# A change to a kernel

A Trainium2 kernel in Tile. Each change is traced through the code before it is run; then its result is given, and at the end why.

## The inputs

From the reference program:

~~~python
D_MODEL = 2048
BATCH = 1
SEQ = 512
DEPTH = 1
GMLP_WIDTH = 1024
GMLP_GROUPS = 8
GMLP_GROUP_DIM = GMLP_WIDTH // GMLP_GROUPS
CHUNK = 128
ATTN_HEADS = 8
HEAD_DIM = 128
ATTN_WIDTH = ATTN_HEADS * HEAD_DIM
Q_LORA_RANK = 512
IDX_HEADS = 16
IDX_HEAD_DIM = 64
IDX_ROPE_DIM = 32
INDEX_TOPK = 256
QUERY_BLOCK = 128
ROPE_THETA = 10000.0
FFN_HIDDEN = -(-8 * D_MODEL // (3 * 256)) * 256
N_MOD = 6
NORM_EPS = 1e-6
COL_UV = 0
COL_QLAT = COL_UV + 2 * GMLP_WIDTH
COL_K = COL_QLAT + Q_LORA_RANK
COL_V = COL_K + ATTN_WIDTH
COL_KIDX = COL_V + ATTN_WIDTH
COL_IDXW = COL_KIDX + IDX_HEAD_DIM
COL_GATE = COL_IDXW + IDX_HEADS
IN_COLS = COL_GATE + 2 * D_MODEL
kernel_name = "hybrid_gmlp_dsa_gated_block"
_drawn_inputs = setup_inputs
def setup_inputs(seed: int = 0) -> dict:
    key = jax.random.key(seed)
    ks = iter(jax.random.split(key, 32))
    f32 = jnp.float32
    def nrm(shape, scale):
        return jax.random.normal(next(ks), shape, f32) * scale
    def gain(shape):
        return 1.0 + 0.1 * jax.random.normal(next(ks), shape, f32)
    L = DEPTH
    return {
        "x": nrm((BATCH, SEQ, D_MODEL), 1.0),
        "c": nrm((BATCH, D_MODEL), 1.0),
        "w_mod": nrm((L, D_MODEL, N_MOD * D_MODEL), 0.5 * D_MODEL ** -0.5),
        "b_mod": nrm((L, N_MOD * D_MODEL), 0.01),
        "g_pre_mix": gain((L, D_MODEL)),
        "g_post_mix": gain((L, D_MODEL)),
        "w_in": nrm((L, D_MODEL, IN_COLS), D_MODEL ** -0.5),
        "gmlp_ln_g": gain((L, GMLP_WIDTH)),
        "gmlp_ln_b": nrm((L, GMLP_WIDTH), 0.02),
        "gmlp_w_s": nrm((L, GMLP_GROUPS, CHUNK, CHUNK), CHUNK ** -0.5),
        "gmlp_b_s": gain((L, GMLP_GROUPS, CHUNK)),
        "q_lat_norm_g": gain((L, Q_LORA_RANK)),
        "w_q_up": nrm((L, Q_LORA_RANK, ATTN_WIDTH), Q_LORA_RANK ** -0.5),
        "w_qidx_up": nrm((L, Q_LORA_RANK, IDX_HEADS * IDX_HEAD_DIM), Q_LORA_RANK ** -0.5),
        "kidx_ln_g": gain((L, IDX_HEAD_DIM)),
        "kidx_ln_b": nrm((L, IDX_HEAD_DIM), 0.02),
        "w_proj_a": nrm((L, GMLP_WIDTH, D_MODEL), GMLP_WIDTH ** -0.5),
        "w_proj_b": nrm((L, ATTN_WIDTH, D_MODEL), ATTN_WIDTH ** -0.5),
        "w_out": nrm((L, D_MODEL, D_MODEL), D_MODEL ** -0.5),
        "g_pre_ffn": gain((L, D_MODEL)),
        "g_post_ffn": gain((L, D_MODEL)),
        "w_ffn_gate": nrm((L, D_MODEL, FFN_HIDDEN), D_MODEL ** -0.5),
        "w_ffn_up": nrm((L, D_MODEL, FFN_HIDDEN), D_MODEL ** -0.5),
        "w_ffn_down": nrm((L, FFN_HIDDEN, D_MODEL), FFN_HIDDEN ** -0.5),
    }
def setup_inputs(seed=0):
    import zlib
    import numpy as np
    out = dict(_drawn_inputs(seed))
    spreads = {}
    factors = {'b_mod': 3.15,
     'gmlp_ln_b': 21.95,
     'q_lat_norm_g': 2.831,
     'kidx_ln_g': 3.442,
     'kidx_ln_b': 8.0,
     'gmlp_ln_g': 2.705}
    for name, (base, spread) in spreads.items():
        noise = np.random.default_rng([zlib.crc32(name.encode()), seed]).standard_normal(out[name].shape)
        drawn = base * np.exp(spread * noise) if base else spread * noise
        out[name] = __import__('jax').numpy.asarray(drawn.astype(out[name].dtype))
    for name, factor in factors.items():
        out[name] = (out[name] * factor).astype(out[name].dtype)
    return out
~~~

## The kernel

This version passes the check below. Parts that the changes do not touch are left out, as marked.

~~~python
from contextlib import ExitStack
import numpy as np
import concourse.bass as bass
import concourse.tile as tile
from concourse import mybir
from concourse.masks import make_identity
F32 = mybir.dt.float32
F32R = mybir.dt.float32r
I32 = mybir.dt.int32
AF = mybir.ActivationFunctionType
ALU = mybir.AluOpType
AX = mybir.AxisListType
P = 128
S = 512
D = 2048
KD = D // P
FF = 5632
KF = FF // P
H = 8
HI = 16
HT = 256
EPS = 1e-6
FILL = -3.3e38
MARK = -3.4028e38
NEG = -1e30
DMA_AHEAD = 4
SPLIT_AHEAD = 2
FILL_UNITS = 4
KA = 6
PREP_RATE = 0.6
MODS_M = 12
EV_SLACK = 0.0
PE_SLACK = 0.3
V_GPM, V_GOM, V_GPF, V_GOF, V_QG, V_LG, V_LB, N_VEC = 0, 16, 32, 48, 64, 68, 76, 84
class Side:
    def __init__(self, name, gen):
        self.name, self.gen, self.hold, self.ready, self.done = name, gen, 0, 0.0, False
        self.kind, self.arg = "ev", 0.0
        self.advance()
    def advance(self):
        try:
            self.kind, self.arg = next(self.gen)
        except StopIteration:
            self.done = True
class Step:
    def __init__(self, src, mm, n=1024, dur=5.2, post=None, pre=None, cost=0.0):
        self.src, self.mm, self.n, self.dur, self.post, self.pre, self.cost = src, mm, n, dur, post, pre, cost
def build(tc, a, out):
    nc = tc.nc
    with ExitStack() as ctx:
        ctx.enter_context(tc.manual_schedule())
        body(ctx, tc, nc, a, out)
def body(ctx, tc, nc, a, out):
    PSUM = bass.MemoryType.PSUM
    sy, gq = nc.sync, nc.gpsimd
    def tt(o, x, y, op):
        nc.vector.tensor_tensor(out=o, in0=x, in1=y, op=op)
    def ts(o, x, s1, op0, s2=None, op1=None):
        kw = {} if op1 is None else {"op1": op1}
        nc.vector.tensor_scalar(out=o, in0=x, scalar1=s1, scalar2=s2, op0=op0, **kw)
    def stt(o, x, s, y, op0, op1, **kw):
        nc.vector.scalar_tensor_tensor(out=o, in0=x, scalar=s, in1=y, op0=op0, op1=op1, **kw)
    def act(o, x, f, **kw):
        nc.scalar.activation(o, x, f, **kw)
    def f32(t):
        return t.bitcast(F32)
    def split(src, h, l):
        nc.scalar.copy(h, src)
        tt(l, src, f32(h), ALU.subtract)
    def pool(name, side="left", **kw):
        return tc.alloc_tile_pool(name=name, bufs=1, side=side, **kw)
    const = ctx.enter_context(tc.tile_pool(name="const", bufs=1))
    wp = ctx.enter_context(tc.tile_pool(name="wp", bufs=1))
    pp = ctx.enter_context(tc.tile_pool(name="pp", bufs=1, space=PSUM))
    drp = ctx.enter_context(tc.tile_pool(name="drp", bufs=1, space=bass.MemoryType.DRAM))
    def ps_mm(name="ps"):
        return pp.tile([P, 512], F32, name=name, tag="mm", bufs=4)
    def ps_aux(name="pa"):
        return pp.tile([P, 512], F32, name=name, tag="aux", bufs=4)
    def banks(name):
        return [ps_mm(name) if i < 4 else ps_aux(name) for i in range(8)]
    plan = []
    side = []
    loaded, parts = {}, {}
    now = {"pe": 0.0, "ve": 0.0}
    def start(name, gen):
        side.append(Side(name, gen))
        side[-1].ready = max(now["ve"], now["pe"]) + 1.0
        side.sort(key=lambda s: s.name in ("mods", "index"))
    def drain(*names):
        for s in list(side):
            while s.name in names and not s.done:
                if s.kind == "ev":
                    now["ve"] += s.arg
                if s.kind == "pe":
                    s.hold = s.arg[1] if isinstance(s.arg, tuple) else s.arg
                if s.kind == "wait":
                    for o in side:
                        if o is not s and not o.done:
                            now["ve"] += o.arg if o.kind == "ev" else 0.0
                            o.hold = o.arg[1] if isinstance(o.arg, tuple) else o.hold
                            o.advance()
                s.advance()
        side[:] = [s for s in side if not s.done]
    def load(i):
        if i < len(plan) and i not in loaded:
            st = plan[i]
            raw = wp.tile([P, 1024], F32, name="wraw", tag="wraw", bufs=3)
            sy.dma_start(raw[:, :st.n], st.src)
            loaded[i] = raw
    def divide(i):
        if i < len(plan) and i not in parts:
            st, raw = plan[i], loaded[i]
            h = wp.tile([P, 1024], F32R, name="wh", tag="wh", bufs=3)
            l = wp.tile([P, 1024], F32R, name="wl", tag="wl", bufs=3)
            split(raw[:, :st.n], h[:, :st.n], l[:, :st.n])
            parts[i] = (h, l)
# ... lines 118 to 155 left out
    def mm3(ps, wh, wl, xh, xl, first, last):
        nc.tensor.matmul(ps, wl, xh, start=first, stop=False)
        nc.tensor.matmul(ps, wh, xh, start=False, stop=False)
        nc.tensor.matmul(ps, wh, xl, start=False, stop=last)
    def nat3(ps, xh, xl, wh, wl, first, last):
        nc.tensor.matmul(ps, xl, wh, start=first, stop=False)
        nc.tensor.matmul(ps, xh, wh, start=False, stop=False)
        nc.tensor.matmul(ps, xh, wl, start=False, stop=last)
    ident = const.tile([P, P], F32, name="ident")
    make_identity(nc, ident)
    ones = const.tile([P, P], F32, name="ones")
    nc.vector.memset(ones, 1.0)
    eps = const.tile([P, 1], F32, name="eps")
    nc.vector.memset(eps, EPS)
    vec = const.tile([P, N_VEC], F32, name="vec")
    bmod = const.tile([P, 96], F32, name="bmod")
    macc = const.tile([P, 2, 96], F32, name="macc")
    mod = const.tile([P, 96], F32, name="mod")
    gsm = const.tile([P, KD], F32, name="gsm")
    gsf = const.tile([P, KD], F32, name="gsf")
    gg = const.tile([P, 32], F32, name="gg")
    q_d = drp.tile([H, P, S], F32, name="q_d")
    k_d = drp.tile([H, P, S], F32, name="k_d")
    kn_d = drp.tile([8, P, 512], F32, name="kn_d")
    v_d = drp.tile([H, P, 4, P], F32, name="v_d")
    qi_d = drp.tile([3, 4, P, 512], F32R, name="qi_d")
    x1_d = drp.tile([4, P, D], F32, name="x1_d")
    gg_d = drp.tile([32, P], F32, name="gg_d")
    xpool = pool("xpool")
    Xh = xpool.tile([P, 2, KD, HT], F32R, name="Xh")
    Xl = xpool.tile([P, 2, KD, HT], F32R, name="Xl")
    def two(t):
        return t.rearrange("p (a t) -> p a t", a=2)
    def xm(t, k):
        return t[:, :, k, :]
    def xs(t, k, tok):
        return t[:, tok // 2, k, (tok % 2) * P:(tok % 2) * P + P]
    def rstd_cols(acc, nt):
        pc = ps_aux("pc")
        for t in range(nt):
            nc.tensor.matmul(pc[:, t:t + 1], acc[:, t * P:(t + 1) * P], ones[:, 0:1], start=True, stop=True)
        return pc
    def rstd_of(pc, nt, n, pl):
        r = pl.tile([P, 4], F32, name="rs", tag="rs", bufs=1)
        act(r[:, :nt], pc[:, :nt], AF.Sqrt, bias=eps[:, 0:1], scale=1.0 / n)
        nc.vector.reciprocal(out=r[:, :nt], in_=r[:, :nt])
        return r
    def row_of(r, nt):
        pb = ps_aux("pb")
        for t in range(nt):
            nc.tensor.matmul(pb[:, t * P:(t + 1) * P], r[:, t:t + 1].to_broadcast([P, P]), ident, start=True, stop=True)
        return pb
    def rstd_row(acc, nt, n, pl):
        return row_of(rstd_of(rstd_cols(acc, nt), nt, n, pl), nt)
    class Mods:
        def __init__(self, name, side_, queue, bufs):
            self.pool, self.queue, self.bufs = pool(name, side_), queue, bufs
            self.cb = self.pool.tile([P, D], F32, name="cb")
            self.raw = {}
        def load(self, i):
            self.raw[i] = []
            for hf in range(2):
                w = self.pool.tile([P, 1024], F32, name="modw", tag="modw", bufs=self.bufs)
                self.queue.dma_start(w, a["w_mod"][i, :, hf * 1024:(hf + 1) * 1024])
                self.raw[i].append(w)
        def half(self, i, hf):
            w = self.raw[i][hf]
            stt(w, w, 1.0, self.cb[:, hf * 1024:(hf + 1) * 1024], ALU.mult, ALU.mult, accum_out=macc[:, hf, i:i + 1])
        def end(self, i):
            stt(mod[:, i:i + 1], macc[:, 0, i:i + 1], macc[:, 1, i:i + 1], bmod[:, i:i + 1], ALU.add, ALU.add)
        def gen(self, rows, cost=2.0):
            rows = list(rows)
            if rows:
                self.load(rows[0])
            for n, i in enumerate(rows):
                for hf in range(2):
                    yield "ev", cost
                    self.half(i, hf)
                self.end(i)
                if n + 1 < len(rows):
                    self.load(rows[n + 1])
    gp = pool("gp", "right")
    vg = gp.tile([P, 4, 1024], F32, name="vg")
    u = gp.tile([P, 8, S], F32, name="u")
    mods = Mods("mp", "left", sy, 4)
    stp = pool("stp")
    xt = [stp.tile([P, 4, S], F32, name=f"xt{g}") for g in range(4)]
# ... lines 243 to 250 left out
    def xk(k):
        return xt[k // 4][:, k % 4, :]
    xac = stp.tile([P, S], F32, name="xac")
    for k in range(KD):
        if k == 0:
            act(xac, xk(0), AF.Square)
        else:
            sq = stp.tile([P, S], F32, name="sq", tag="sq", bufs=2)
# ... lines 259 to 261 left out
    rx = stp.tile([P, S], F32, name="rx")
    nc.scalar.copy(rx, pb)
    def prep_a(k):
        mods.half(16 + k, 0)
        mods.half(16 + k, 1)
        mods.end(16 + k)
        mods.load(k)
        tt(xk(k), xk(k), rx, ALU.mult)
    def prep_b(k):
        mods.half(k, 0)
        mods.half(k, 1)
        mods.end(k)
        if k + 1 < KD:
            mods.load(17 + k)
        stt(gsm[:, k:k + 1], mod[:, 16 + k:17 + k], 1.0, vec[:, V_GPM + k:V_GPM + k + 1], ALU.add, ALU.mult)
        act(xk(k), xk(k), AF.Identity, bias=mod[:, k:k + 1], scale=gsm[:, k:k + 1])
        nc.scalar.copy(xm(Xh, k), two(xk(k)))
    def prep(k):
        if k == 0:
            prep_a(0)
        prep_b(k)
        if k + 1 < KD:
            prep_a(k + 1)
        tt(xm(Xl, k), two(xk(k)), f32(xm(Xh, k)), ALU.subtract)
    cur = {}
    def natural8(w, key, ks, first, last, post=None, pre=None):
        for k in ks:
            def mm(h, l, k=k):
                if k == first:
                    cur[key] = banks(key)
                for c in range(2):
                    for t in range(4):
                        nat3(cur[key][c * 4 + t], xs(Xh, k, t), xs(Xl, k, t), h[:, c * 512:(c + 1) * 512],
                             l[:, c * 512:(c + 1) * 512], k == first, k == last)
            plan.append(Step(a[w][k], mm, post=post if k == last else None,
                             pre=(lambda k=k: pre(k)) if pre else None))
    def feats8(w, key, ks, first, last, post=None, pre=None):
        for k in ks:
            def mm(h, l, k=k):
                if k == first:
                    cur[key] = banks(key)
                for m in range(8):
                    mm3(two(cur[key][m]), h[:, m * P:(m + 1) * P], l[:, m * P:(m + 1) * P], xm(Xh, k), xm(Xl, k),
                        k == first, k == last)
            plan.append(Step(a[w][k], mm, post=post if k == last else None,
                             pre=(lambda k=k: pre(k)) if pre else None))
    def natural4(src, key, nk, lhs, toks, done, pre=None):
        for kk in range(nk // 2):
            def mm(h, l, kk=kk):
                if kk == 0:
                    cur[key] = {t: ps_mm(key) for t in toks}
                for j in range(2):
                    k = 2 * kk + j
                    for t in toks:
                        xh, xl = lhs(k, t)
                        nat3(cur[key][t], xh, xl, h[:, j * 512:(j + 1) * 512], l[:, j * 512:(j + 1) * 512],
                             k == 0, k == nk - 1)
            end = kk == nk // 2 - 1
            plan.append(Step(src(kk), mm, dur=1.3 * len(toks), pre=pre if kk == 0 else None,
                             post=(lambda: done(cur[key])) if end else None))
    def ftile(src, ng, xh, xl, bank, done, m=P, n=S, pre=None):
        key = {}
        for g in range(ng):
            def mm(h, l, g=g):
                if g == 0:
                    key["ps"] = bank()
                o = two(key["ps"][:m]) if n == S else key["ps"][:m, :n]
                for j in range(8):
                    k = g * 8 + j
                    mm3(o, h[:, j * m:(j + 1) * m], l[:, j * m:(j + 1) * m], xh(k), xl(k), k == 0, k == ng * 8 - 1)
            plan.append(Step(src(g), mm, n=8 * m, dur=5.2 * n / S, pre=pre if g == 0 else None,
                             post=(lambda: done(key["ps"])) if g == ng - 1 else None))
    def hx(k):
        return xm(Xh, k)
    def lx(k):
        return xm(Xl, k)
    def xlhs(k, t):
        return xs(Xh, k, t), xs(Xl, k, t)
    prepared = {"n": 0, "f": 0.0}
    def prep_by(n):
        while prepared["n"] < min(n, KD):
            prep(prepared["n"])
            prepared["n"] += 1
            if prepared["n"] == KD:
                start("mods", mods.gen(range(32, 32 + MODS_M)))
    def prep_rate(k, n):
        prepared["f"] += n
        while prepared["f"] >= 1.0:
            prepared["f"] -= 1.0
            prep_by(prepared["n"] + 1)
        prep_by(k + 2)
    def gv_half():
        for i in range(8):
            nc.scalar.copy(vg[:, i % 4, (i // 4) * 512:(i // 4) * 512 + 512], cur["gps"][i])
    def u_half():
        for i in range(8):
            nc.scalar.copy(u[:, i, :], cur["ups"][i])
    gw = {}
    def rope(pl, dst, src, heads, half, c, s):
        x1, x2 = src[:, :, 0:half], src[:, :, half:2 * half]
        tm = [pl.tile([P, 256], F32, name=f"rt{i}", tag=f"rt{i}", bufs=1) for i in range(4)]
        t1, t2, t3, t4 = [t[:, :heads * half].rearrange("p (h d) -> p h d", d=half) for t in tm]
        tt(t1, x2, s, ALU.mult)
        tt(t3, x1, c, ALU.mult)
        tt(t2, x1, s, ALU.mult)
        tt(t4, x2, c, ALU.mult)
        tt(dst[:, :, 0:half], t3, t1, ALU.subtract)
        tt(dst[:, :, half:2 * half], t4, t2, ALU.add)
    def tables(pl, *names):
        t = {}
        for n in names:
            t[n] = pl.tile([P, 4, 64 if n[3] == "q" else 16], F32, name=n)
            gq.dma_start(t[n], a[n])
        return t
    def rope_q(pl, tab, dst, src, t):
        rope(pl, dst.rearrange("p (h d) -> p h d", d=P), src.rearrange("p (h d) -> p h d", d=P), 4, 64,
             tab["cosq"][:, t:t + 1, :].to_broadcast([P, 4, 64]), tab["sinq"][:, t:t + 1, :].to_broadcast([P, 4, 64]))
    kx = {}
    def k_out():
        stp.release()
        p = kx["p"] = pool("kxp")
        tab = tables(p, "cosq", "sinq")
        e = []
        for i in range(8):
            e.append(p.tile([P, 512], F32, name=f"kx{i}"))
# ... lines 387 to 390 left out
        def chain():
            for i in range(8):
                yield "ev", 2.2
                rope_q(p, tab, e[i], e[i], i % 4)
                gq.dma_start(kn_d[i], e[i])
        start("krope", chain())
        g = gw["p"] = pool("gw", "right")
        gw["bs"] = g.tile([P, 8, P], F32, name="bs")
        gw["ws"] = g.tile([P, 8, P], F32, name="ws")
        gw["trw"] = g.tile([P, P], F32, name="trw")
        gq.dma_start(gw["bs"], a["gmlp_b_s"].partition_broadcast(P))
        gq.dma_start(gw["ws"], a["gmlp_w_s"])
        gq.dma_start(gw["trw"], a["trw"])
    natural8("w_gv", "gps", range(KA), 0, KA - 1, gv_half, lambda k: prep_by(k + 2))
    feats8("w_u", "ups", range(KA), 0, KA - 1, u_half, lambda k: prep_rate(0, PREP_RATE))
    natural8("w_k", "kps", range(KD), 0, KD - 1, k_out, lambda k: prep_rate(k, PREP_RATE))
    def gv_end():
# ... lines 408 to 411 left out
        def ln():
            yield "ev", 2.0
            mk = g.tile([P, P], I32, name="mk")
            zero = g.tile([P, P], F32, name="zero")
# ... lines 416 to 419 left out
            mv = g.tile([P, 4, 2], F32, name="gmv")
            for t in range(4):
                act(vg[:, t, :], vg[:, t, :], AF.Gelu_apprx_tanh)
                yield "ev", 1.4
                st = g.tile([P, 2, 6], F32, name="gst", tag="gst", bufs=2)
# ... lines 425 to 427 left out
            sd = g.tile([P, 4], F32, name="gsd")
            rs = g.tile([P, 4], F32, name="grs")
# ... lines 430 to 437 left out
    def u_end():
        drain("ln", "mods", "krope")
        kx["p"].release()
        mods.pool.release()
        ya["p"] = pool("ya_p")
        ya["h"] = ya["p"].tile([P, 8, S], F32R, name="ya_h")
        ya["l"] = ya["p"].tile([P, 8, S], F32R, name="ya_l")
# ... lines 445 to 447 left out
        def sv():
            act(u[:, 0, :], u[:, 0, :], AF.Gelu_apprx_tanh)
            for w in range(8):
                yield "pe", 2
                sv = ps_aux("sv")
                for c in range(4):
                    nc.tensor.matmul(sv[:, c * P:(c + 1) * P], vg[:, c, w * P:(w + 1) * P], ws[:, w, :],
                                     start=True, stop=True)
                rw = ps_aux("rw")
# ... lines 457 to 460 left out
                t0 = g.tile([P, P], F32, name="t0", tag="t0", bufs=1)
                stt(t0, rw[:, :P], vec[:, V_LB + w:V_LB + w + 1], bs[:, w, :], ALU.mult, ALU.add)
                t1 = g.tile([P, 4, P], F32, name="t1", tag="t1", bufs=1)
                stt(t1, sv.rearrange("p (c t) -> p c t", t=P), vec[:, V_LG + w:V_LG + w + 1],
                    t0[:, None, :].to_broadcast([P, 4, P]), ALU.mult, ALU.add)
                t1 = t1.rearrange("p c t -> p (c t)")
                tt(t1, t1, u[:, w, :], ALU.mult)
                split(t1, ya["h"][:, w, :], ya["l"][:, w, :])
        start("sv", sv())
    natural8("w_gv", "gps2", range(KA, KD), KA, KD - 1, gv_end)
    feats8("w_u", "ups2", range(KA, KD), KA, KD - 1, u_end)
    ql = {}
    def ql_start():
        ql["g0"] = pool("gap0")
        ql["mg"] = [ql["g0"].tile([P, S], F32, name=f"mg{j}") for j in range(3)]
        p = ql["p"] = pool("qlp")
        ql["h"] = p.tile([P, 4, S], F32R, name="qlh")
        ql["l"] = p.tile([P, 4, S], F32R, name="qll")
        tp = ql["tp"] = pool("qtp", "right")
        ql["ac"] = tp.tile([P, S], F32, name="qac")
        ql["raw"] = ql["mg"][:3] + [tp.tile([P, S], F32, name="qraw")]
    def ql_done(m):
        def done(ps):
            raw = ql["raw"][m]
            nc.scalar.copy(raw, ps)
            if m == 0:
                act(ql["ac"], raw, AF.Square)
            else:
                sq = ql["tp"].tile([P, S], F32, name="qsq", tag="qsq", bufs=1)
                act(sq, raw, AF.Square)
                tt(ql["ac"], ql["ac"], sq, ALU.add)
            if m == 3:
                start("qln", qln())
        return done
    def qln():
        p = ql["tp"]
        yield "pe", 1
        pc = rstd_cols(ql["ac"], 4)
        yield "ev", 0.3
        r = rstd_of(pc, 4, 512, p)
        yield "pe", 1
        pb = row_of(r, 4)
        for m in range(4):
            yield "ev", 1.3
            raw = ql["raw"][m]
            stt(raw, raw, vec[:, V_QG + m:V_QG + m + 1], pb, ALU.mult, ALU.mult)
            nc.scalar.copy(ql["h"][:, m, :], raw)
            tt(ql["l"][:, m, :], raw, f32(ql["h"][:, m, :]), ALU.subtract)
    for m in range(4):
        ftile(lambda g, m=m: a["w_ql"][m, g], 2, hx, lx, ps_mm, ql_done(m), pre=ql_start if m == 0 else None)
    M = {}
    def m_start():
        drain("sv", "qln")
        ql["tp"].release()
        gw["p"].release()
        gp.release()
        b = M["bp"] = pool("bias_p", "right")
        M["bias"] = [b.tile([P, P * (i + 1)], F32, name=f"bias{i}") for i in range(4)]
        kk = M["kkp"] = pool("kkp", "right")
        M["tri"] = kk.tile([P, P], F32, name="tri")
        M["idxw"] = kk.tile([P, 4, HI], F32, name="idxw")
        M["kk_h"] = kk.tile([P, S], F32R, name="kk_h")
        M["kk_l"] = kk.tile([P, S], F32R, name="kk_l")
        p = M["p"] = pool("kvp")
        M.update(tables(p, "cosq", "sinq", "cosi", "sini"))
        gq.dma_start(M["tri"], a["tri"])
        for n in ("kidx_ln_g", "kidx_ln_b"):
            M[n] = p.tile([P, 64], F32, name=n)
            gq.dma_start(M[n], a[n].partition_broadcast(P))
    def to_heads(dst_d, c, t, ps):
        o = M["p"].tile([P, 512], F32, name="kT", tag="kT", bufs=2)
        nc.scalar.copy(o, ps)
        gq.dma_start(dst_d[c * 4:(c + 1) * 4, :, t * P:(t + 1) * P].rearrange("h p t -> p h t"),
                     o.rearrange("p (h t) -> p h t", t=P))
    def ki_done(ps):
        m_start()
        p = M["p"]
        kiT = p.tile([P, 512], F32, name="kiT", tag="krope", bufs=3)[:80]
        nc.scalar.copy(kiT, ps[:80])
        def chain():
            yield "pe", 1
            kin = ps_aux("kin")
            for t in range(4):
                nc.tensor.transpose(kin[:, t * P:t * P + 80], kiT[:, t * P:(t + 1) * P], ident[:80, :80])
            yield "ev", 3.5
            kv = kin.rearrange("p (t d) -> p t d", d=P)
            ts(M["idxw"], kv[:, :, 64:80], float(HI ** -0.5 * 64 ** -0.5), ALU.mult)
            mv = p.tile([P, 4, 2], F32, name="kmv")
            for t in range(4):
                st = p.tile([P, 6], F32, name="kst", tag="kst", bufs=2)
                nc.vector.bn_stats(out=st, in_=kv[:, t, 0:64])
                nc.vector.bn_aggr(out=mv[:, t, :], in_=st)
            sd = p.tile([P, 4], F32, name="ksd")
            rs = p.tile([P, 4], F32, name="krs")
            act(sd, mv[:, :, 1], AF.Sqrt, bias=eps[:, 0:1], scale=1.0)
            kn = p.tile([P, 512], F32, name="kn", tag="krope", bufs=3)[:, :256].rearrange("p (t d) -> p t d", d=64)
            for t in range(4):
                ts(kn[:, t, :], kv[:, t, 0:64], mv[:, t, 0:1], ALU.subtract)
            nc.vector.reciprocal(out=rs, in_=sd)
            for t in range(4):
                stt(kn[:, t, :], kn[:, t, :], rs[:, t:t + 1], M["kidx_ln_g"], ALU.mult, ALU.mult)
            tt(kn, kn, M["kidx_ln_b"][:, None, :].to_broadcast([P, 4, 64]), ALU.add)
            yield "ev", 4.0
            rope(p, kn, kn, 4, 16, M["cosi"], M["sini"])
            h = p.tile([P, 512], F32R, name="knh", tag="kT", bufs=2)[:, :256].rearrange("p (t d) -> p t d", d=64)
            nc.scalar.copy(h, kn)
            two_ = [p.tile([P, 512], F32, name=f"ks{i}", tag="kev", bufs=4).rearrange("p (t a d) -> p t a d", a=2, d=64)
                    for i in range(2)]
            for i in range(2):
                nc.scalar.copy(two_[0][:, :, i, :], f32(h))
            tt(two_[1][:, :, 0, :], kn, f32(h), ALU.subtract)
            nc.vector.tensor_copy(two_[1][:, :, 1, :], two_[1][:, :, 0, :])
            yield "pe", 2
            pt = [ps_aux("kt") for _ in range(2)]
            for i in range(2):
                for t in range(4):
                    nc.tensor.transpose(pt[i][:, t * P:(t + 1) * P], two_[i][:, t].rearrange("p a d -> p (a d)"), ident)
            yield "ev", 0.5
            nc.scalar.copy(M["kk_h"], pt[0])
            nc.scalar.copy(M["kk_l"], pt[1])
        def kt_chain():
            x = {}
            def fetch(i):
                if i < 8:
                    x[i] = p.tile([P, 512], F32, name="kn", tag="kn", bufs=2)
                    gq.dma_start(x[i], kn_d[i])
            fetch(0)
            for i in range(8):
                fetch(i + 1)
                yield "next", 0.0
                yield "pe", 1
                pt = ps_aux("kt")
                for hh in range(4):
                    nc.tensor.transpose(pt[:, hh * P:(hh + 1) * P], x[i][:, hh * P:(hh + 1) * P], ident)
                yield "ev", 0.1
                to_heads(k_d, i // 4, i % 4, pt)
        start("ki", chain())
        start("kt", kt_chain())
    ftile(lambda g: a["w_ki"][g], 2, hx, lx, ps_aux, ki_done, m=80)
    def evac(ps):
        out_ = {}
        for n, t in enumerate(ps):
            out_[t] = M["p"].tile([P, 512], F32, name="kev", tag="kev", bufs=4)
            nc.scalar.copy(out_[t], ps[t])
        return out_
    def rope_heads(dst_d, c, last=False):
        def done(ps):
            drain("rope")
            e = evac(ps)
            p = M["p"]
            def chain():
                for t0 in range(0, 4, 2):
                    rs = []
                    for t in range(t0, t0 + 2):
                        yield "ev", 2.2
                        x = p.tile([P, 512], F32, name="krope", tag="krope", bufs=3)
                        rope_q(p, M, x, e[t], t)
                        rs.append(x)
                    yield "pe", 2
                    pt = [ps_aux("pt") for _ in rs]
                    for x, q in zip(rs, pt):
                        for hh in range(4):
                            nc.tensor.transpose(q[:, hh * P:(hh + 1) * P], x[:, hh * P:(hh + 1) * P], ident)
                    yield "ev", 0.1
                    for t, q in zip(range(t0, t0 + 2), pt):
                        to_heads(dst_d, c, t, q)
            start("rope", chain())
            if last:
                start("after", g_start())
        return done
    def v_done(c):
        def done(ps):
            for t, e in evac(ps).items():
                gq.dma_start(v_d[c * 4:(c + 1) * 4, :, t, :].rearrange("h p d -> p h d"),
                             e.rearrange("p (h d) -> p h d", d=P))
        return done
    def qi_done(c):
        def done(ps):
            drain("rope")
            e = evac(ps)
            p = M["p"]
            def chain():
                for t in ps:
                    yield "ev", 2.2
                    ev = e[t].rearrange("p (h d) -> p h d", d=64)
                    rope(p, ev, ev, 8, 16, M["cosi"][:, t:t + 1, :].to_broadcast([P, 8, 16]),
                         M["sini"][:, t:t + 1, :].to_broadcast([P, 8, 16]))
                    qs = []
                    for g in range(2):
                        q = p.tile([P, 512], F32R, name="qs", tag="krope", bufs=3)
                        qs.append(q)
                        q = q.rearrange("p (h a d) -> p h a d", a=2, d=64)
                        nc.scalar.copy(q[:, :, 0, :], ev[:, g * 4:g * 4 + 4])
                        tt(q[:, :, 1, :], ev[:, g * 4:g * 4 + 4], f32(q[:, :, 0, :]), ALU.subtract)
                    yield "pe", 2
                    pt = [ps_aux("pt") for _ in range(2)]
                    for g in range(2):
                        for w in range(4):
                            nc.tensor.transpose(pt[g][:, w * P:(w + 1) * P],
                                                f32(qs[g][:, w * P:(w + 1) * P]), ident)
                    yield "ev", 0.1
                    for g in range(2):
                        o = p.tile([P, 512], F32R, name="qiT", tag="kT", bufs=2)
                        nc.scalar.copy(o, pt[g])
                        gq.dma_start(qi_d[t - 1, c * 2 + g], o)
                M[f"qi{c}"] = True
            start("rope", chain())
            if c == 0:
                start("index", index())
        return done
    def qlhs(k, t):
        return ql["h"][:, k, t * P:(t + 1) * P], ql["l"][:, k, t * P:(t + 1) * P]
    def index():
        def me():
            return [s for s in side if s.name == "index"][0]
        bias, tri = M["bias"], M["tri"]
        ix = M["ixp"] = pool("ixp", "right")
        nc.vector.tensor_copy(bias[0], tri)
        low = ix.tile([P, P], F32, name="low")
        ts(low, tri, FILL / NEG, ALU.mult)
        m8 = ix.tile([P, 4, 8], F32, name="m8")
        todo = [(i, c * 2 + g) for c in range(2) for i in (3, 2, 1) for g in range(2)]
        gran = {}
        def fetch(n):
            if n < len(todo) and n not in gran and f"qi{todo[n][1] // 2}" in M:
                i, g = todo[n]
                gran[n] = ix.tile([P, 512], F32R, name="qT", tag="qT", bufs=2)
                gq.dma_start(gran[n], qi_d[i - 1, g])
        for c in range(2):
            while f"qi{c}" not in M:
                yield "wait", 0.0
            for n, i in enumerate((3, 2, 1)):
                w, acc = P * (i + 1), bias[i]
                h = 0
                while h < 8:
                    for f in range(2):
                        fetch(c * 6 + n * 2 + h // 4 + f)
                    yield "pe", (1, min(4, 8 - h))
                    pl = []
# ... lines 700 to 707 left out
                    for q in pl:
                        rl = ix.tile([P, S], F32, name="rl", tag="rl", bufs=3)
                        act(rl[:, :w], q[:, :w], AF.Relu)
                        sc = M["idxw"][:, i, c * 8 + h:c * 8 + h + 1]
                        if c == 0 and h == 0:
                            ts(acc, rl[:, :w], sc, ALU.mult)
                        else:
# ... lines 715 to 726 left out
        M["indexed"] = True
    def chunk(w, c, nk, lhs, toks, done, pre=None):
        natural4(lambda kk: a[w][c, kk], f"{w}{c}", nk, lhs, toks, done, pre)
    G = {}
    def g_start():
        yield "ev", 0.0
        while any(s.name in ("rope", "kt") and not s.done for s in side):
            yield "wait", 0.0
        M["p"].release()
        ql["p"].release()
        G["gap"] = pool("gap")
        ql["mg"] += [G["gap"].tile([P, S], F32, name=f"mg{j}") for j in range(3, 13)]
        G["ybp"] = pool("ybp")
        G["yb"] = G["ybp"].tile([P, 8, S], F32, name="yb")
        while "indexed" not in M:
            yield "wait", 0.0
        M["ixp"].release()
        M["kkp"].release()
        yield from attention()
        G["atp"].release()
        M["bp"].release()
        g2 = G["g2"] = pool("mgp2", "right")
        ql["mg"] += [g2.tile([P, S], F32, name=f"mg{j}") for j in range(13, KD)]
        G["mods"] = Mods("mp2", "right", gq, 4)
        gq.dma_start(G["mods"].cb, a["c"].partition_broadcast(P))
        start("mods", G["mods"].gen(range(32 + MODS_M, 96)))
    def attention():
        at = G["atp"] = pool("atp", "right")
        bias = M["bias"]
        units = [(h, pr) for h in range(H) for pr in ((0, 3), (1, 2))]
        hd, soft, trans, yps = {}, {}, {}, {}
        def fetch(h):
            if h < H:
                t = [at.tile([P, S], F32, name=n, tag=n, bufs=2) for n in ("qh", "kh", "vh")]
                gq.dma_start(t[0], q_d[h])
                gq.dma_start(t[1], k_d[h])
                gq.dma_start(t[2].rearrange("p (t d) -> p t d", d=P), v_d[h])
                hd[h] = t
        def parts_(pr):
            return [(pr[0], 0), (pr[1], P * (pr[0] + 1))]
        def values(n):
            h, pr = units[n]
            if pr[0] == 0:
                yps[h] = ps_mm("yp")
            pT, vh = trans.pop(n), hd[h][2]
            for i, o in parts_(pr):
                for w in range(i + 1):
                    nc.tensor.matmul(yps[h][:, i * P:(i + 1) * P], vh[:, w * P:(w + 1) * P],
                                     pT[:, o + w * P:o + (w + 1) * P], start=(w == 0), stop=(w == i))
        fetch(0)
        yield "ev", 0.0
        pts, pss = {}, {}
        for s in range(len(units) + 2):
            if s % 2 == 0 and s < len(units):
                fetch(s // 2 + 1)
            yield "pe", 4
            if s >= 2:
# ... lines 784 to 797 left out
            yield "ev", 2.6
            if s >= 2 and s % 2 == 1:
                h = units[s - 2][0]
                nc.scalar.copy(G["yb"][:, h, :], yps.pop(h))
            if s < len(units):
                pr = units[s][1]
                sc = soft[s] = at.tile([P, 640], F32, name="sc", tag="sc", bufs=2)
                mx = at.tile([P, 2], F32, name="mx", tag="mx", bufs=2)
                sm = at.tile([P, 2], F32, name="sm", tag="sm", bufs=2)
# ... lines 807 to 815 left out
            if 1 <= s <= len(units):
                n = s - 1
                pT = trans[n] = at.tile([P, 640], F32, name="pT", tag="pT", bufs=2)
# ... lines 819 to 825 left out
    def gate(w, j, dst, pre=None):
        ftile(lambda g: a[w][j, g], 2, hx, lx, ps_mm, lambda ps: act(dst(), ps, AF.Tanh, scale=0.5), pre=pre)
    def project(w, j, dst, pre=None):
        def done(ps):
            stt(dst(), dst(), 1.0, ps, ALU.add, ALU.mult)
            if w == "w_proj_b":
                tt(ql["mg"][j], ql["mg"][j], dst(), ALU.add)
                merged(j)
        ftile(lambda g: a[w][j], 1, lambda k: two(ya["h"][:, k, :]), lambda k: two(ya["l"][:, k, :]), ps_mm, done,
              pre=pre)
    def gated_a(j):
        gate("w_ga", j, lambda j=j: ql["mg"][j])
        project("w_proj_a", j, lambda j=j: ql["mg"][j])
    gated_a(0)
    chunk("w_qi", 0, 4, qlhs, range(1, 4), qi_done(0))
# ... lines 841 to 849 left out
    def gb_of(j):
        def tile_():
            if j not in gb:
                gb[j] = G["gbp"].tile([P, S], F32, name="gb", tag="gb", bufs=4)
            return gb[j]
        return tile_
    def b_start():
        drain("after")
        for h in range(H):
            split(G["yb"][:, h, :], ya["h"][:, h, :], ya["l"][:, h, :])
        G["ybp"].release()
        G["gbp"] = pool("gbp")
    def merged(j):
        if j == KD - 4:
            start("merge", merge_all())
        elif j > KD - 4:
            split(two(ql["mg"][j]), xm(Xh, j), xm(Xl, j))
    def merge_all():
        for j in range(KD - 3):
            yield "ev", 0.7
            split(two(ql["mg"][j]), xm(Xh, j), xm(Xl, j))
    first = True
    for j in list(range(KD - 3, KD)) + list(range(KD - 3)):
# ... lines 873 to 878 left out
    O = {}
    def o_start():
        drain("merge", "mods")
        G["mods"].pool.release()
        G["g2"].release()
        G["gbp"].release()
        G["gap"].release()
        ql["g0"].release()
        ya["p"].release()
        O["p"] = p = pool("op")
# ... lines 889 to 892 left out
        O["row"] = p.tile([P, D], F32, name="ggrow")
        def rows():
            yield "pe", 1
            pg = ps_aux("pg")
            nc.tensor.transpose(pg[:32, :P], gg, ident)
            yield "ev", 0.1
            e = p.tile([32, P], F32, name="gge")
            nc.scalar.copy(e, pg[:32, :P])
            gq.dma_start(gg_d, e)
            gq.dma_start(O["row"], gg_d[0:16].rearrange("a b -> (a b)").partition_broadcast(P))
        start("rows", rows())
    def mix_start(hf):
        p = O["p"]
        O["mix", hf] = p.tile([P, 2, D], F32, name="mix", tag="mix", bufs=2)
        O["ssq", hf] = p.tile([P, 2, 4], F32, name="ssq", tag="ssq", bufs=2)
        O["x", hf] = p.tile([P, 2, D], F32, name="xn", tag="xn", bufs=1)
        for t in range(2):
            gq.dma_start(O["x", hf][:, t, :], a["x"][hf * 2 + t])
    def mix_done(hf, g):
        mix, ssq = O["mix", hf], O["ssq", hf]
        for t in range(2):
            for c in range(2):
                ps, o = O["ps"][t, c], g * 1024 + c * 512
                junk = O["p"].tile([P, 512], F32, name="junk", tag="junk", bufs=2)
                act(junk, ps, AF.Square, scale=0.5, accum_out=ssq[:, t, g * 2 + c:g * 2 + c + 1])
                tt(mix[:, t, o:o + 512], ps, O["row"][:, o:o + 512], ALU.mult)
        if g == 1:
            start("mix", mix_chain(hf))
    def root(ssq, p):
        r = p.tile([P, 1], F32, name="rc", tag="rc", bufs=4)
        nc.vector.reduce_sum(out=r, in_=ssq, axis=AX.X)
        act(r, r, AF.Sqrt, bias=eps[:, 0:1], scale=1.0 / D)
        return r
    def mix_chain(hf):
# ... lines 927 to 931 left out
        ss2 = p.tile([P, 2, 2], F32, name="ss2", tag="ss2", bufs=2)
        r2 = {}
        def norm(t):
            nc.vector.reciprocal(out=r2[t], in_=r2[t])
            for c in range(2):
                act(xn[:, t, c * 1024:(c + 1) * 1024], mix[:, t, c * 1024:(c + 1) * 1024], AF.Copy,
                    scale=r2[t][:, 0:1])
        for t in range(2):
            for c in range(2):
# ... lines 941 to 943 left out
                junk = p.tile([P, 1024], F32, name="junk2", tag="junk2", bufs=1)
                act(junk, m, AF.Square, accum_out=ss2[:, t, c:c + 1])
                if t == 1 and c == 0:
                    norm(0)
            gq.dma_start(x1_d[hf * 2 + t], mix[:, t, :])
            yield "next", 0.2
            r2[t] = root(ss2[:, t, :], p)
        yield "next", 0.2
        norm(1)
        yield "next", 0.0
        for kk in range(0, KD, 4):
            yield "pe", 2
# ... lines 956 to 960 left out
            for j in range(4):
                yield "ev", 0.4
                k = kk + j
                h2 = p.tile([P, HT], F32, name="h2", tag="h2", bufs=2)
# ... lines 965 to 968 left out
    for hf in range(2):
        for g in range(2):
            for k in range(KD):
                def mm(h, l, hf=hf, g=g, k=k):
                    if k == 0:
                        O["ps"] = {(t, c): ps_mm("po") for t in range(2) for c in range(2)}
                    for t in range(2):
                        for c in range(2):
                            nat3(O["ps"][t, c], xs(Xh, k, hf * 2 + t), xs(Xl, k, hf * 2 + t),
                                 h[:, c * 512:(c + 1) * 512], l[:, c * 512:(c + 1) * 512], k == 0, k == KD - 1)
                def pre(hf=hf, g=g, k=k):
                    if hf == 0 and g == 0 and k == 0:
                        o_start()
                    if g == 0 and k == 8:
                        mix_start(hf)
                plan.append(Step(a["w_out"][g, k], mm, dur=2.6, pre=pre,
                                 post=(lambda hf=hf, g=g: mix_done(hf, g)) if k == KD - 1 else None))
    hid = {}
    def hid_of(j):
        if j not in hid:
            hid[j] = O["fp"][-1].tile([P, S], F32, name=f"hid{j}")
        return hid[j]
    def unit(j, hf, pre=None):
        n, o = (S, 0) if hf is None else (HT, hf * HT)
        sg = {}
        def gate_done(ps):
            sg[0] = O["fp"][0].tile([P, S], F32, name="sg", tag="sg", bufs=2)
            act(sg[0][:, :n], ps[:, :n], AF.Silu)
        def up_done(ps):
            tt(hid_of(j)[:, o:o + n], sg[0][:, :n], ps[:, :n], ALU.mult)
        xh = hx if hf is None else lambda k: Xh[:, hf, k, :]
        xl = lx if hf is None else lambda k: Xl[:, hf, k, :]
        ftile(lambda g: a["w_ffn_gate"][j, g], 2, xh, xl, ps_mm, gate_done, n=n, pre=pre)
        ftile(lambda g: a["w_ffn_up"][j, g], 2, xh, xl, ps_mm, up_done, n=n)
    def f_start():
        drain("mix")
        O["p"].release()
        O["fp"].append(pool("fp1", "right"))
# ... lines 1007 to 1012 left out
    E = {}
    def d_start():
        xpool.release()
        p = E["p"] = pool("dp")
        E["row"] = p.tile([P, D], F32, name="frow")
        gq.dma_start(E["row"], gg_d[16:32].rearrange("a b -> (a b)").partition_broadcast(P))
        E["f"] = p.tile([P, 4, 1024], F32, name="fo")
        E["x1"] = p.tile([P, 4, D], F32, name="x1")
        E["ssq"] = p.tile([P, 4, 4], F32, name="fssq")
    def d_split(k):
        hh = E["p"].tile([P, S], F32R, name="hh", tag="hh", bufs=3)
        hl = E["p"].tile([P, S], F32R, name="hl", tag="hl", bufs=3)
        split(hid[k], hh, hl)
        E[k] = hh, hl
    def f_of(t, g, c):
        return E["f"][:, t, c * 512:(c + 1) * 512] if g == 0 else hid[t * 2 + c]
    def d_evac(t, g):
        for c in range(2):
            ps = E["ps"][t, c]
            o = g * 1024 + c * 512
            junk = E["p"].tile([P, 512], F32, name="junk", tag="junk", bufs=2)
            act(junk, ps, AF.Square, accum_out=E["ssq"][:, t, g * 2 + c:g * 2 + c + 1])
            tt(f_of(t, g, c), ps, E["row"][:, o:o + 512], ALU.mult)
    def d_mm(t, k, h, l):
        hh, hl = E[k]
        for c in range(2):
            nat3(E["ps"][t, c], hh[:, t * P:(t + 1) * P], hl[:, t * P:(t + 1) * P], h[:, c * 512:(c + 1) * 512],
                 l[:, c * 512:(c + 1) * 512], k == 0, k == KF - 1)
    def d_end(t):
        d_evac(t, 1)
        r = root(E["ssq"][:, t, :], E["p"])
        nc.vector.reciprocal(out=r, in_=r)
        f, o = E["f"][:, t, :], out[t]
        stt(f, f, r, E["x1"][:, t, :1024], ALU.mult, ALU.add)
        sy.dma_start(o[:, :1024], f)
        for c in range(2):
            f, n = f_of(t, 1, c), 1024 + c * 512
            stt(f, f, r, E["x1"][:, t, n:n + 512], ALU.mult, ALU.add)
            sy.dma_start(o[:, n:n + 512], f)
    for g in range(2):
        for k in range(KF):
            def mm(h, l, g=g, k=k):
                if k == 0:
                    b = banks("dn")
                    E["ps"] = {(t, c): b[t * 2 + c] for t in range(4) for c in range(2)}
                if g == 1 and k == KF - 2:
                    E["w"] = h, l
                    return
                for t in range(4):
                    if g == 1 and k == KF - 1:
                        d_mm(t, k - 1, *E["w"])
                    d_mm(t, k, h, l)
                    if g == 1 and k == KF - 1:
                        d_end(t)
            def pre(g=g, k=k):
                if g == 0 and k == 0:
                    d_start()
                    d_split(0)
                    d_split(1)
                if k + 2 < KF:
                    d_split(k + 2)
                elif g == 0:
                    d_split(k + 2 - KF)
                if g == 1 and k == 4:
                    for t in range(4):
                        gq.dma_start(E["x1"][:, t, :], x1_d[t])
            def post(g=g):
                for t in range(4):
                    d_evac(t, 0)
# ... lines 1082 to 1087 left out
def _rope(seq, dim):
    inv = (np.float32(1.0) / (np.float32(10000.0) ** (np.arange(0, dim, 2, dtype=np.float32) / np.float32(dim))))
    ang = np.arange(seq, dtype=np.float32)[:, None] * inv.astype(np.float32)[None, :]
    return np.cos(ang), np.sin(ang)
def _tiles(w, g=8, m=P):
    K, M = w.shape
    return w.reshape(K // (P * g), g, P, M // m, m).transpose(3, 0, 2, 1, 4).reshape(M // m, K // (P * g), P, g * m)
def _col(v, n):
    return np.asarray(v).reshape(n, P).T
# ... lines 1097 to 1136 left out
def program(shapes):
    import concourse.bacc as bacc
    nc = bacc.Bacc("TRN2", target_bir_lowering=False, num_devices=1)
    aps = {n: nc.dram_tensor(f"in_{n}_dram", s, F32, kind="ExternalInput").ap() for n, s in shapes.items()}
    out = nc.dram_tensor("out_0_dram", (4, P, D), F32, kind="ExternalOutput").ap()
    with tile.TileContext(nc) as tc:
        build(tc, aps, out)
    return nc
def kernel(**inputs):
    from concourse.bass_utils import run_bass_kernel_spmd
    arrays = layout(inputs)
    nc = program({n: v.shape for n, v in arrays.items()})
    r = run_bass_kernel_spmd(nc, [{f"in_{n}_dram": v for n, v in arrays.items()}], core_ids=[0])
    got = np.asarray(r.results[0]["out_0_dram"])
    return np.ascontiguousarray(got.reshape(1, S, D))
~~~

## The check

Each version is built for the chip and then run in the instruction-level simulator with its race detector on. The run must end, and the outputs must be finite and agree with the reference within bounds. A version can fail by a data race, a semaphore race, a deadlock, NaN or inf, wrong values, a read of memory that it has not written, or a refusal by the build. The simulator fills memory that was never written with NaN and refuses most reads of bytes that still belong to an earlier tile. Tile gives a tile its slot at its first write; tiles of one tag take their slots in the order in which the code first writes them, while other ready work may be reordered; a deadlock over slots is found when the kernel is built.

## Change 1, to the kernel above

~~~diff
--- before.py
+++ after.py
@@ -510,7 +510,6 @@
         ftile(lambda g, m=m: a["w_ql"][m, g], 2, hx, lx, ps_mm, ql_done(m), pre=ql_start if m == 0 else None)
     M = {}
     def m_start():
-        drain("sv", "qln")
         ql["tp"].release()
         gw["p"].release()
         gp.release()
@@ -522,26 +521,30 @@
         M["kk_h"] = kk.tile([P, S], F32R, name="kk_h")
         M["kk_l"] = kk.tile([P, S], F32R, name="kk_l")
         p = M["p"] = pool("kvp")
-        M.update(tables(p, "cosq", "sinq", "cosi", "sini"))
-        gq.dma_start(M["tri"], a["tri"])
         for n in ("kidx_ln_g", "kidx_ln_b"):
             M[n] = p.tile([P, 64], F32, name=n)
             gq.dma_start(M[n], a[n].partition_broadcast(P))
+        M.update(tables(p, "cosi", "sini", "cosq", "sinq"))
+        gq.dma_start(M["tri"], a["tri"])
     def to_heads(dst_d, c, t, ps):
         o = M["p"].tile([P, 512], F32, name="kT", tag="kT", bufs=2)
         nc.scalar.copy(o, ps)
         gq.dma_start(dst_d[c * 4:(c + 1) * 4, :, t * P:(t + 1) * P].rearrange("h p t -> p h t"),
                      o.rearrange("p (h t) -> p h t", t=P))
     def ki_done(ps):
-        m_start()
-        p = M["p"]
-        kiT = p.tile([P, 512], F32, name="kiT", tag="krope", bufs=3)[:80]
+        kiT = ql["tp"].tile([P, S], F32, name="kiT", tag="qsq", bufs=1)[:80]
         nc.scalar.copy(kiT, ps[:80])
         def chain():
+            while any(s.name in ("sv", "qln") and not s.done for s in side):
+                yield "wait", 0.0
             yield "pe", 1
             kin = ps_aux("kin")
             for t in range(4):
                 nc.tensor.transpose(kin[:, t * P:t * P + 80], kiT[:, t * P:(t + 1) * P], ident[:80, :80])
+            m_start()
+            p = M["p"]
+            start("kt", kt_chain())
+            yield "next", 0.0
             yield "ev", 3.5
             kv = kin.rearrange("p (t d) -> p t d", d=P)
             ts(M["idxw"], kv[:, :, 64:80], float(HI ** -0.5 * 64 ** -0.5), ALU.mult)
@@ -579,7 +582,7 @@
             nc.scalar.copy(M["kk_h"], pt[0])
             nc.scalar.copy(M["kk_l"], pt[1])
         def kt_chain():
-            x = {}
+            x, p = {}, M["p"]
             def fetch(i):
                 if i < 8:
                     x[i] = p.tile([P, 512], F32, name="kn", tag="kn", bufs=2)
@@ -595,9 +598,9 @@
                 yield "ev", 0.1
                 to_heads(k_d, i // 4, i % 4, pt)
         start("ki", chain())
-        start("kt", kt_chain())
     ftile(lambda g: a["w_ki"][g], 2, hx, lx, ps_aux, ki_done, m=80)
     def evac(ps):
+        drain("ki")
         out_ = {}
         for n, t in enumerate(ps):
             out_[t] = M["p"].tile([P, 512], F32, name="kev", tag="kev", bufs=4)
@@ -689,6 +692,9 @@
         for c in range(2):
             while f"qi{c}" not in M:
                 yield "wait", 0.0
+            for f in range(2):
+                fetch(c * 6 + f)
+                yield "next", 0.0
             for n, i in enumerate((3, 2, 1)):
                 w, acc = P * (i + 1), bias[i]
                 h = 0
@@ -735,7 +741,7 @@
         M["p"].release()
         ql["p"].release()
         G["gap"] = pool("gap")
-        ql["mg"] += [G["gap"].tile([P, S], F32, name=f"mg{j}") for j in range(3, 13)]
+        ql["mg"] += [G["gap"].tile([P, S], F32, name=f"mg{j}") for j in range(3, 14)]
         G["ybp"] = pool("ybp")
         G["yb"] = G["ybp"].tile([P, 8, S], F32, name="yb")
         while "indexed" not in M:
@@ -746,7 +752,7 @@
         G["atp"].release()
         M["bp"].release()
         g2 = G["g2"] = pool("mgp2", "right")
-        ql["mg"] += [g2.tile([P, S], F32, name=f"mg{j}") for j in range(13, KD)]
+        ql["mg"] += [g2.tile([P, S], F32, name=f"mg{j}") for j in range(14, KD)]
         G["mods"] = Mods("mp2", "right", gq, 4)
         gq.dma_start(G["mods"].cb, a["c"].partition_broadcast(P))
         start("mods", G["mods"].gen(range(32 + MODS_M, 96)))
~~~

### Trace

1. Hunks in order.
 - `m_start` loses `drain("sv", "qln")`.
 - `m_start` issues the `kidx_ln` loads before the tables, which now start with `cosi`, `sini`.
 - `ki_done` puts `kiT` in `ql["tp"]`, tag `qsq`. Its chain waits for `sv` and `qln`, transposes into `kin`, then calls `m_start` and starts `kt`.
 - `kt_chain` takes `p` from `M["p"]`.
 - `evac` begins with `drain("ki")`.
 - `index` fetches two granules (tag `qT`, 2 slots) before each half.
 - `gap` holds mg3 to mg13, and `mgp2` holds mg14 and mg15.

2. Names in the moved code. `chain` binds `p = M["p"]` only after `m_start()`, and every use of `p` comes later. `start("kt", kt_chain())` runs the generator to its first yield, including `fetch(0)`, after `M["p"]` exists. `kiT` is a closure over `ki_done`. `tables` selects width by `n[3] == "q"`, so the new name order leaves the shapes right (16 for `cosi`, 64 for `cosq`).

3. `kiT` storage. `qsq` has one slot of [P, S] F32, 2048 bytes, the same size as `sq`. The third and last `sq` is read by `tt(ql["ac"], ...)` in `ql_done(3)`, emitted before w_ki ends. The first 80 partitions are copied from `ps[:80]`, and exactly `kiT[:, t*P:(t+1)*P]` over 80 partitions is transposed. `ql["tp"].release()` follows the four transposes in code order, so the release depends on them. Source and destination are legal: ScalarE reads PSUM and writes SBUF, TensorE reads SBUF.

4. Pool release order. On the right the stack is `gp`, `gw`, `qtp`, and `m_start` releases `qtp`, `gw`, `gp`. Could `sv` or `qln` still use them? The chain loops on `s.name in ("sv", "qln") and not s.done`, so both generators have emitted everything before `m_start`. The printed steps between w_ki and the first `evac` are `gated_a(0)` and the first `w_qi` chunk, and they allocate no SBUF pool. Closed.

5. Is `M` filled before use? The first printed user is `qi_done(0)`: `drain("rope")`, then `evac`, whose `drain("ki")` runs the chain out. In `drain`, kind "wait" advances every other side, so `sv` and `qln` finish and the loop ends. `start("kt")` then alters `side` while `drain` iterates over `list(side)`, a copy. `index` starts after that `evac`, so `kk_h`, `kk_l`, `idxw` and `tri` are written. Later `evac` calls find no "ki" side and do nothing.

6. The removed drain also guarded other readers. `ql["raw"]` is `ql["mg"][:3]` plus `qraw`, and `gated_a(0)` writes `ql["mg"][0]` through Tanh. Can that write be emitted before `qln` reads raw[0]? `qln` starts at the end of w_ql m=3. Two w_ki steps and two gate steps of nominal 5.2 follow, about 20.8 units, before the gate's post. `qln` needs pe 1, ev 0.3, pe 1, then ev 1.3 for raw[0]. That is little work against four steps, but no printed wait enforces it. The side loop, `run`, is partly left out, so its exact advance cannot be followed.

7. The same question for `ql["h"]` and `ya`. `project("w_proj_a", 0)` reads `ya["h"][:, 0..7]` in the fifth step after `qln` starts, and `w_qi` reads `ql["h"]` from the sixth. The remaining `qln` work is four ev items of 1.3, 5.2 in total. `sv` starts in `u_end`, before eight w_ql steps, so it has about 8 × 5.2 + 4 × 5.2 = 62.4 nominal units for eight passes, near 7.8 per pass. One pass has a 128-wide `stt`, a 512-wide `stt`, a 512-wide `tt` and a split. By the fp32 VectorE rate in the Trainium skill (VectorE: DVE Perf Modes), about 1 element per cycle plus a fixed cost, these come to roughly 2 to 3 µs. Each step's weight split of 1024 elements adds about 1.2 µs. The margin is comfortable, though it rests on pacing and not on a drain. The order stays possible to break, not shown broken.

8. PSUM `aux`, four slots. `kin` is held across "next" and "ev" 3.5. `sv` and `qln` are over by then, gate, project and chunk use `ps_mm`, and `rope` cannot start before `drain("ki")`. Only `kt` competes, holding one `pt` until its `to_heads`. `ki` later takes two `kt` banks, after `kin` has been read. At most three are live.

9. SBUF tags. `knh` shares `kT` (2 slots) with `to_heads`, but it is written and read inside one segment without a yield. `kev` has four slots: `ks0` and `ks1` are transposed before `evac` proceeds, because of `drain("ki")`. `krope` loses `kiT`, and `kn` uses one of three. `kn_d` was written by `krope`, drained in `u_end`.

10. `index`. For c=0, fetch(0) and fetch(1) fill both slots; at n=0, h=0 both are already in `gran`. At n=1, h=0, fetch(2) and fetch(3) are still made by the old line. For c=1, fetch(6) and fetch(7) follow the c=0 loop, so granules 4 and 5 have been consumed in code order. The guard `f"qi{...}" in M` holds after the while loop. The numbering c*6 + n*2 + g matches `todo`. The matmul lines themselves are left out.

11. Space around attention, in bytes.
 - Left: const about 3200, wp 36864, xpool 65536, ya 32768, gap0 6144, gap 11 × 2048 = 22528, ybp 16384, in all 183424.
 - Right: bias 5120; atp qh/kh/vh 12288, sc 5120, pT 5120, small about 128, in all 27776.
 - Sum 211200, against about 208 KiB by the Trainium skill (SBUF — State Buffer). Parts of attention are left out, so up to about 1,600 bytes of unseen tiles would still fit.
 - After attention: 183424 + mgp2 4096 + mp2 (8192 + 16384) = 212096, the same total as before the change, since one tile moved from right to left. It fits.

12. mg indexing. `range(3, 14)` then `range(14, KD)` keeps the list position equal to j, and mg13 exists earlier than before.

13. Weighing. Names, slots, banks, releases and the prefetch all close. The riskiest new access is the Tanh write to `ql["mg"][0]` beside `qln`'s read, with the `ya` read next. Only pacing over four or five steps covers them; `drain("ki")` in `evac` covers users after the first `evac`. A failure there would be wrong values or an unwritten read, and the second risk is unseen attention tiles. A pass is the likelier forecast.

Verdict before the run: it passes the check (chance of passing: 70 in 100).

### Result

The version passed the check.

## Why change 1 passed

A near version deadlocked:

~~~text
DeadlockException: Deadlock detected!
Tile wraw_3069 (needed by I-3070, InstDMACopy from kernel.py::109) is waiting for a slot of tag 'wraw' (without tag= or offset=, a tile's tag is its name) of pool 'wp' (bufs=3); all of that tag's slots are held by wraw_2889, wraw_2944, wraw_2999.
Tile kev_2990 (needed by I-2991, InstTensorCopy from kernel.py::608) is waiting for a slot of tag 'kev' (without tag= or offset=, a tile's tag is its name) of pool 'kvp' (bufs=4); all of that tag's slots are held by kev_2986, kev_2988, ks0_2962, ks1_2963.
[cut]
~~~

From that version to this one:

~~~diff
--- before.py
+++ after.py
@@ -601,6 +601,5 @@
     ftile(lambda g: a["w_ki"][g], 2, hx, lx, ps_aux, ki_done, m=80)
     def evac(ps):
-        if "p" not in M:
-            drain("ki")
+        drain("ki")
         out_ = {}
         for n, t in enumerate(ps):
~~~

The weak place is tag `kev` of `kvp`, with `bufs=4`. The chain in `ki_done` takes two slots for `ks0` and `ks1`; their last readers are the transposes after `yield "pe", 2`. The first `evac`, from `qi_done(0)` with `range(1, 4)`, takes three more: five tiles for four slots.

`drain("ki")` runs the chain to its end, so those transposes stand in the code before the first `kev` copy.

The near version drained only under `if "p" not in M`. `m_start()` sets `M["p"]` midway through the chain, so a chain stopped past it was left unfinished. The message shows this: `kev_2990` waits while `kev_2986`, `kev_2988`, `ks0_2962` and `ks1_2963` hold the slots. The transposes that would free `ks0` and `ks1` were emitted only after that copy. A later weight split, `nc.scalar.copy(h, src)`, queues behind the waiting copy, which fits `wraw_3069` waiting too; the cut message does not print how the loop closes.

The rule, a tile holds its slot until its last access, here its last reader, comes from the message and the code. Before change 1, `ki` began at once in `ki_done`; that this head start protected `kev` is likely.

On a chip. No chip run of this version is shown, and a pass in the simulator leaves that open.

The trace in hindsight. Step 9 decided it: "`ks0` and `ks1` are transposed before `evac` proceeds, because of `drain("ki")`", though it did not count 3 + 2 = 5 against four slots.

Step 10 is loose. It says "fetch(6) and fetch(7) follow the c=0 loop". If `h` steps by 4 (those lines are left out), the old line already calls fetch(6) at n=2, h=4, and fetch(2) at n=0, h=4; fetch(6) then goes out there when `qi1` is set.

Recounted and right: steps 6, 7 (20.8, 62.4) and 11 (211200 and 212096 bytes against about 208 KiB).

Steps 6 and 7 rested on the left-out `run`, step 11 on left-out attention lines. The pass settles the space doubt and, for this built order, the `ql["mg"][0]` and `ya` doubts.

To carry over. When a generator of side work is started later, count each shared tag's slots at the next allocator, and check that tiles still awaiting their readers are finished there, not merely that the pool exists.
